# A change to a kernel

A Trainium2 kernel in Tile for eight cores. Each change is traced through the code before it is run; then its result is given, and at the end why.

## The inputs

From the reference program:

~~~python
D_MODEL = 1024
BATCH = 1
SEQ = 512
DEPTH = 1
N_HEADS = 8
HEAD_DIM = 64
ATTN_WIDTH = N_HEADS * HEAD_DIM
MOBA_BLOCK = 256
MOBA_TOPK = 3
MOBA_Q_CHUNK = 64
POOL_WINDOWS = (2, 4, 8, 16)
POOL_GROUPS = len(POOL_WINDOWS)
POOL_WIDTH = D_MODEL // 2
POOL_GROUP_WIDTH = POOL_WIDTH // POOL_GROUPS
N_BRANCHES = 2
IN_WIDTH = 3 * ATTN_WIDTH + POOL_WIDTH + N_BRANCHES * D_MODEL
REL_BUCKETS = 32
REL_MAX_DIST = 128
N_EXPERT_GROUPS = 4
EXPERTS_PER_GROUP = 8
N_EXPERTS = N_EXPERT_GROUPS * EXPERTS_PER_GROUP
EXPERT_TOPK = 2
D_EXPERT = D_MODEL // 2
N_MOD = 6
EPS = 1e-6
NEG_INF = -1e30
kernel_name = "hybrid_moba_pool_hmoe_adaln_block"
_drawn_inputs = setup_float32
def setup_float32(seed: int = 0) -> dict:
    key = jax.random.key(0)
    ks = jax.random.split(key, 22)
    f32 = jnp.float32
    D = D_MODEL
    PGW = POOL_GROUP_WIDTH
    def nrm(k, shape, s):
        return jax.random.normal(k, shape, f32) * s
    return {
        "x": nrm(ks[0], (BATCH, SEQ, D), 1.0),
        "c": nrm(ks[1], (BATCH, D), 1.0),
        "w_ada": nrm(ks[2], (DEPTH, D, N_MOD * D), 0.5 * D ** -0.5),
        "b_ada": nrm(ks[3], (DEPTH, N_MOD * D), 0.02),
        "norm1_g": 1.0 + nrm(ks[4], (DEPTH, D), 0.05),
        "w_in": nrm(ks[5], (DEPTH, D, IN_WIDTH), D ** -0.5),
        "b_gate": nrm(ks[6], (DEPTH, N_BRANCHES * D), 0.02),
        "rel_bias": nrm(ks[7], (REL_BUCKETS, N_HEADS), 0.5),
        "pool_w": nrm(ks[8], (DEPTH, POOL_GROUPS, PGW, PGW), PGW ** -0.5),
        "pool_scale": 1.0 + nrm(ks[9], (DEPTH, POOL_WIDTH), 0.1),
        "w_branch_attn": nrm(ks[10], (DEPTH, ATTN_WIDTH, D), ATTN_WIDTH ** -0.5),
        "w_branch_pool": nrm(ks[11], (DEPTH, POOL_WIDTH, D), POOL_WIDTH ** -0.5),
        "w_out": nrm(ks[12], (DEPTH, D, D), D ** -0.5),
        "norm2_g": 1.0 + nrm(ks[13], (DEPTH, D), 0.05),
        "w_router_group": nrm(ks[14], (DEPTH, D, N_EXPERT_GROUPS), D ** -0.5),
        "b_router_group": nrm(ks[15], (DEPTH, N_EXPERT_GROUPS), 0.01),
        "w_router_expert": nrm(ks[16], (DEPTH, D, N_EXPERTS), D ** -0.5),
        "b_router_expert": nrm(ks[17], (DEPTH, N_EXPERTS), 0.01),
        "w_expert_gate": nrm(ks[18], (DEPTH, N_EXPERTS, D, D_EXPERT), D ** -0.5),
        "w_expert_up": nrm(ks[19], (DEPTH, N_EXPERTS, D, D_EXPERT), D ** -0.5),
        "w_expert_down": nrm(ks[20], (DEPTH, N_EXPERTS, D_EXPERT, D), D_EXPERT ** -0.5),
        "norm_f_g": 1.0 + nrm(ks[21], (D,), 0.05),
    }
def setup_float32(seed=0):
    import zlib
    import numpy as np
    out = dict(_drawn_inputs(seed))
    spreads = {}
    factors = {'b_ada': 3.203,
     'norm1_g': 4.895,
     'b_gate': 8.0,
     'rel_bias': 4.289,
     'pool_scale': 3.345,
     'norm2_g': 3.212,
     'b_router_group': 26.183,
     'b_router_expert': 8.0}
    for name, (base, spread) in spreads.items():
        noise = np.random.default_rng([zlib.crc32(name.encode()), seed]).standard_normal(out[name].shape)
        drawn = base * np.exp(spread * noise) if base else spread * noise
        out[name] = jnp.asarray(drawn.astype(out[name].dtype))
    for name, factor in factors.items():
        out[name] = (out[name] * factor).astype(out[name].dtype)
    return out
def setup_inputs():
    return {k: jnp.asarray(v).astype(jnp.bfloat16) for k, v in setup_float32(0).items()}
~~~

## The kernel

This version passes the check below.

~~~python
import math
import numpy as np
import concourse.bass as bass
from concourse import mybir
DT = mybir.dt
F32, BF, FH = DT.float32, DT.bfloat16, DT.float16
AF = mybir.ActivationFunctionType
ALU = mybir.AluOpType
AX = mybir.AxisListType
GRP = [list(range(8))]
C = 64
def input_shard_spec():
    e = (None, ("core_a", "core_b", "hbm"), None, None)
    return {"w_expert_gate": e, "w_expert_up": e, "w_expert_down": e}
def _bucket(n):
    n = np.maximum(n, 0)
    nf = np.maximum(n, 1).astype(np.float32)
    large = 16 + (np.log(nf / np.float32(16)) / np.float32(math.log(8.0)) * np.float32(16)).astype(np.int32)
    return np.where(n < 16, n, np.minimum(large, 31))
def _consts():
    c = {}
    oh = np.zeros((32, 512), np.float32)
    m = np.arange(512)
    oh[_bucket(511 - m), m] = 1.0
    c["onehot"] = oh
    band = np.zeros((8, 128, 288), np.float32)
    sl, tl = np.arange(128)[:, None], np.arange(144)[None, :]
    for r in range(8):
        w = (2, 4, 8, 16)[r // 2]
        inw = ((tl >= sl) & (tl - sl < w)).astype(np.float32)
        eye = (tl == sl).astype(np.float32)
        band[r, :, 0:144] = inw / np.minimum(tl + 1, w) - eye
        band[r, :, 144:288] = inw / w - eye
    c["band"] = band
    return c
def kernel(tc, ins, outs):
    nc = tc.nc
    out = outs[0]
    V, A, G, PE, SP = nc.vector, nc.scalar, nc.gpsimd, nc.tensor, nc.sync
    pid = nc.partition_id()
    import ml_dtypes
    cs = _consts()
    dr = {"onehot": nc.inline_tensor(cs["onehot"].astype(ml_dtypes.bfloat16), name="c_onehot")}
    dr["band"] = nc.inline_tensor(cs["band"].reshape(1024, 288).astype(np.float16), name="c_band")
    rsc = nc.dram_tensor("rsc", [640], BF)
    from contextlib import ExitStack
    st = ExitStack()
    with st:
        st.enter_context(tc.manual_schedule())
        cpool = st.enter_context(tc.sbuf_pool(name="cpool", bufs=1))
        xpool = st.enter_context(tc.sbuf_pool(name="xpool", bufs=1))
        psp = st.enter_context(tc.psum_pool(name="psp", bufs=8))
        def ps(dt=F32, tag="ps"):
            return psp.tile([128, 512 if dt == F32 else 1024], dt, name=tag, tag=tag, bufs={"ps": 5, "s": 3}[tag])
        def ct(shape, dt, name, pool=None):
            return (pool or cpool).tile(shape, dt, name=name)
        def open_cc(outs_, n):
            es = ExitStack()
            cc = es.enter_context(tc.collective(replica_groups=GRP, shared_outs=[o[:] for o in outs_], sems=n))
            return es, cc
        def send(cc, j, dst, src, pat, form="rearrange", **kw):
            inc = cc.remote_dma_broadcast_einops(dst[:], src[:], remote_sem=cc.sems[j], **{form: pat}, **kw)
            cc.wait_inc(cc.sems[j], inc, acquire=[dst[:]])
        e1 = ExitStack()
        wp = st.enter_context(tc.sbuf_pool(name="wp", bufs=1))
        early = e1.enter_context(tc.sbuf_pool(name="early", bufs=1))
        SYNC = mybir.DependencyInfo(mybir.DependencyClass.Sync, mybir.DependencyReason.DATA)
        chain, named = [], []
        def after(inst, on):
            tc.add_manual_dep(inst.ins, on.ins.name, SYNC, reason="load order")
        def big(dst, src, depth=3):
            i = SP.dma_start(out=dst, in_=src)
            chain.append(i)
            if len(chain) > depth:
                after(i, chain[-1 - depth])
            named.append(i)
            return i
        def pieces(dst, src, n, q, depth=3):
            w = n // q
            for h in range(q):
                big(dst[:, w * h:w * h + w], src[:, w * h:w * h + w], depth)
        def row128(ap):
            return ap.rearrange("(a b) -> a b", b=128)
        adaA = early.tile([128, 8, 256], BF, name="adaA", tag="ap")
        adav = ins["w_ada"][0, :, bass.ds(pid * 256, 256)].rearrange("(k p) n -> p k n", p=128)
        for h in range(2):
            SP.dma_start(out=adaA[:, 4 * h:4 * h + 4], in_=adav[:, 4 * h:4 * h + 4])
        crow = early.tile([8, 128], BF, name="crow")
        A.dma_start(out=crow[:], in_=row128(ins["c"][0]))
        rows = early.tile([128, 128], BF, name="rows")
        V.memset(rows[:], 0.0)
        A.dma_start(out=rows[8:56, :], in_=row128(ins["b_ada"][0]))
        A.dma_start(out=rows[56:64, :], in_=row128(ins["norm1_g"][0]))
        onehot = early.tile([32, 512], BF, name="onehot")
        A.dma_start(out=onehot[:], in_=dr["onehot"][:, :])
        relb = early.tile([32, 1], BF, name="relb")
        SP.dma_start(out=relb[:], in_=ins["rel_bias"][:, bass.ds(pid, 1)])
        x_sb = early.tile([128, 4, 1024], BF, name="x_sb", tag="xw")
        xv = ins["x"][0].rearrange("(t p) f -> p t f", p=128)
        pieces(x_sb, xv, 4, 2)
        one1 = early.tile([1, 8], F32, name="one1")
        V.memset(one1[:], 0.0)
        A.activation(one1[:], one1[:], AF.Tanh)
        wqk = early.tile([128, 8, 4, 64], BF, name="wqk")
        wv = ins["w_in"][0].rearrange("(k p) (w n) -> p k w n", p=128, w=8)
        for w in range(4):
            chain.append(SP.dma_start(out=wqk[:, :, w, :], in_=wv[:, :, w, bass.ds(pid * 64, 64)]))
        wz = early.tile([128, 8, 256], BF, name="wz")
        adaB = wp.tile([128, 8, 512], BF, name="adaB", tag="adaB")
        def loads1a():
            for b in range(2):
                big(wz[:, :, 128 * b:128 * b + 128], ins["w_in"][0, :, 2048 + 1024 * b:3072 + 1024 * b][:, bass.ds(pid * 128, 128)].rearrange("(k p) n -> p k n", p=128))
        def loads1b():
            av = ins["w_ada"][0, :, 2048:6144][:, bass.ds(pid * 512, 512)].rearrange("(k p) n -> p k n", p=128)
            for h in range(2):
                big(adaB[:, 4 * h:4 * h + 4], av[:, 4 * h:4 * h + 4])
        wr = ct([128, 8, 36], BF, "wr")
        brow = ct([64, 36], BF, "brow")
        pwb = wp.tile([64, 8, 128], BF, name="pwb")
        wbp = wp.tile([128, 4, 128], BF, name="wbp")
        wba = wp.tile([128, 4, 128], BF, name="wba")
        wo = wp.tile([128, 8, 1024], BF, name="wo")
        band = early.tile([128, 2, 144], FH, name="band")
        rowb = early.tile([128, 128], BF, name="rowb")
        G.memset(rowb[:], 0.0)
        def loads2():
            SP.dma_start(out=band[:], in_=dr["band"][bass.ds(pid * 128, 128), :].rearrange("p (a b) -> p a b", a=2))
            SP.dma_start(out=rowb[64:72, :], in_=row128(ins["norm2_g"][0]))
            SP.dma_start(out=rowb[72:80, :], in_=row128(ins["norm_f_g"]))
            SP.dma_start(out=rowb[80:84, :], in_=row128(ins["pool_scale"][0]))
            for b in range(2):
                SP.dma_start(out=rowb[84 + b:85 + b, :], in_=ins["b_gate"][0:1, 1024 * b:1024 * b + 1024][:, bass.ds(pid * 128, 128)])
            SP.dma_start(out=pwb[:], in_=ins["pool_w"][0].rearrange("g (h p) n -> p (g h) n", p=64))
            big(wbp[:], ins["w_branch_pool"][0, :, bass.ds(pid * 128, 128)].rearrange("(g q) n -> q g n", q=128))
            big(wba[:], ins["w_branch_attn"][0, :, bass.ds(pid * 128, 128)].rearrange("(q t) n -> q t n", t=4))
            SP.dma_start(out=wr[:, :, 0:4], in_=ins["w_router_group"][0].rearrange("(k p) n -> p k n", p=128))
            SP.dma_start(out=wr[:, :, 4:36], in_=ins["w_router_expert"][0].rearrange("(k p) n -> p k n", p=128))
            SP.dma_start(out=brow[:, 0:4], in_=ins["b_router_group"][0:1, :].broadcast_to([64, 4]))
            SP.dma_start(out=brow[:, 4:36], in_=ins["b_router_expert"][0:1, :].broadcast_to([64, 32]))
            pieces(wo, ins["w_out"][0].rearrange("(k q) n -> q k n", q=128), 8, 8, 4)
        EW = {}
        def load_gu(e, pool):
            g = pool.tile([128, 8, 512], BF, name="eg%d" % e)
            u = pool.tile([128, 8, 512], BF, name="eu%d" % e)
            d = pool.tile([128, 4, 1024], BF, name="ed%d" % e)
            pieces(g, ins["w_expert_gate"][0, e].rearrange("(k p) n -> p k n", p=128), 8, 4, 4)
            pieces(u, ins["w_expert_up"][0, e].rearrange("(k p) n -> p k n", p=128), 8, 4, 4)
            EW[e] = (g, u, d)
        def load_down(e, h):
            hs = slice(512 * h, 512 * h + 512)
            pieces(EW[e][2][:, :, hs], ins["w_expert_down"][0, e].rearrange("(k p) n -> p k n", p=128)[:, :, hs], 4, 2, 4)
        mAg = ct([128, 8, 2], F32, "mAg")
        esA, ccA = open_cc([mAg], 1)
        onesb = ct([128, 128], BF, "onesb")
        G.memset(onesb[:], 1.0)
        ident = ct([128, 128], BF, "ident")
        G.affine_select(ident[:], onesb[:], pattern=[[-1, 128]], compare_op=ALU.is_equal, fill=0.0, base=0, channel_multiplier=1)
        flip = early.tile([128, 128], BF, name="flip")
        G.affine_select(flip[:], onesb[:], pattern=[[1, 128]], compare_op=ALU.is_equal, fill=0.0, base=-127, channel_multiplier=1)
        epsc = ct([128, 1], F32, "epsc")
        G.memset(epsc[:], 1e-6)
        nh = ct([128, 4], F32, "nh")
        G.memset(nh[:], -0.5)
        onesf = ct([128, 128], F32, "onesf")
        G.memset(onesf[:], 1.0)
        identf = ct([128, 128], F32, "identf")
        G.tensor_copy(identf[:], ident[:])
        identh = ct([128, 128], FH, "identh")
        G.tensor_copy(identh[:], ident[:])
        qcol = early.tile([128, 1], F32, name="qcol")
        G.memset(qcol[0:64, :], 0.125)
        G.memset(qcol[64:128, :], 1.0)
        wrm = ct([128, 512], BF, "wrm")
        G.memset(wrm[:], 0.0)
        def warm(n):
            w = ps()
            for i in range(n):
                PE.matmul(w[:], lhsT=wrm[:, 0:128], rhs=wrm[:], start=True, stop=True)
        cp_ = ps(BF)
        PE.transpose(cp_[:, 0:8], crow[:], ident[0:8, 0:8])
        cth = early.tile([128, 8], F32, name="cth")
        A.activation(cth[:], cp_[:, 0:8], AF.Tanh, scale=0.5)
        V.tensor_scalar(cth[:], cth[:], 0.5, 0.5, op0=ALU.mult, op1=ALU.add)
        ca = early.tile([128, 8], F32, name="ca")
        V.tensor_tensor(ca[:], cth[:], cp_[:, 0:8], op=ALU.mult)
        ch = early.tile([128, 8, 2], BF, name="ch")
        V.tensor_copy(ch[:, :, 0], ca[:])
        V.tensor_tensor(ch[:, :, 1], ca[:], ch[:, :, 0], op=ALU.subtract)
        def ada(wt, n, name):
            p = ps()
            first = True
            for k in range(8):
                for j in range(n):
                    PE.matmul(p[:, 2 * j:2 * j + 2], lhsT=wt(k)[:, 128 * j:128 * j + 128], rhs=ch[:, k, :], start=first, stop=(k == 7 and j == n - 1), skip_group_check=True)
                    first = False
            m = early.tile([128, n], F32, name=name)
            V.tensor_reduce(m[:], p[:, 0:2 * n].rearrange("p (n t) -> p n t", t=2), axis=AX.X, op=ALU.add)
            return m
        mA = ada(lambda k: adaA[:, k], 2, "mA")
        send(ccA, 0, mAg, mA, "R p f -> S p R f", form="repeat")
        esA.close()
        mBg = ct([128, 8, 4], F32, "mBg")
        dG = wp.tile([64, 8, 512], FH, name="dG")
        oG = wp.tile([128, 4, 512], FH, name="oG")
        mx_ = wp.tile([128, 16, 64], FH, name="mx_")
        xT = early.tile([128, 8, 512], BF, name="xT")
        ss = early.tile([128, 4], F32, name="ss")
        sqj = early.tile([128, 1024], BF, name="sqj", tag="sw")
        def xt(h, kh):
            tp = ps(BF)
            for kk in range(4):
                for t in range(2):
                    PE.transpose(tp[:, kk * 256 + t * 128:kk * 256 + t * 128 + 128], x_sb[:, 2 * h + t, (4 * kh + kk) * 128:(4 * kh + kk) * 128 + 128], ident[:])
            V.tensor_copy(xT[:, 4 * kh:4 * kh + 4, 256 * h:256 * h + 256], tp[:].rearrange("p (a b) -> p a b", a=4))
        def sqa(t):
            A.activation(sqj[:], x_sb[:, t, :], AF.Square, accum_out=ss[:, t:t + 1])
        rs = early.tile([128, 4], F32, name="rs")
        dgs = []
        def rms(t0_, t1_):
            G.tensor_scalar(ss[:, t0_:t1_], ss[:, t0_:t1_], 1.0 / 1024, 1e-6, op0=ALU.mult, op1=ALU.add)
            G.tensor_tensor(rs[:, t0_:t1_], ss[:, t0_:t1_], nh[:, t0_:t1_], op=ALU.pow)
            for t in range(t0_, t1_):
                dg = early.tile([128, 128], F32, name="dg%d" % t, tag="dg", bufs=4)
                G.tensor_scalar(dg[:], identf[:], rs[:, t:t + 1], None, op0=ALU.mult)
                dgs.append(dg)
        rp = ps()
        PE.matmul(rp[0:1, 0:512], lhsT=relb[:], rhs=onehot[:], start=True, stop=True)
        rrow = early.tile([1, 640], BF, name="rrow")
        G.memset(rrow[:], -1e30)
        V.tensor_copy(rrow[:, 0:512], rp[0:1, 0:512])
        xt(0, 0)
        sqa(0)
        xt(0, 1)
        sqa(1)
        rms(0, 2)
        vtp = ps(BF)
        PE.transpose(vtp[:, 0:128], rows[:], ident[:])
        xt(1, 0)
        vt = ct([128, 128], F32, "vt")
        V.tensor_copy(vt[:], vtp[:, 0:128])
        xt(1, 1)
        sqa(2)
        sqa(3)
        rms(2, 4)
        tb = early.tile([128, 512], BF, name="tb")
        SP.dma_start(out=rsc[:].rearrange("(a b) -> a b", a=1), in_=rrow[:])
        loads1a()
        SP.dma_start(out=tb[:], in_=bass.AP(rsc, 0, [[1, 128], [1, 512]]))
        loads1b()
        loads2()
        n0 = len(named)
        for e in range(3):
            load_gu(e, xpool)
        modA = ct([128, 16], F32, "modA")
        V.tensor_tensor(modA[:], mAg[:].rearrange("p r n -> p (r n)"), vt[:, 8:24], op=ALU.add)
        a1 = ct([128, 8], F32, "a1")
        V.scalar_tensor_tensor(a1[:], modA[:, 8:16], 1.0, vt[:, 56:64], op0=ALU.add, op1=ALU.mult)
        sh = early.tile([128, 8, 2], BF, name="sh")
        V.tensor_copy(sh[:, :, 0], modA[:, 0:8])
        V.tensor_tensor(sh[:, :, 1], modA[:, 0:8], sh[:, :, 0], op=ALU.subtract)
        warm(6)
        wh = early.tile([128, 8, 512], FH, name="wh", tag="xw")
        wl = early.tile([128, 8, 256], FH, name="wl", tag="sw")
        for k in range(8):
            wk = wqk[:, k].rearrange("p a b -> p (a b)")
            A.activation(wh[:, k, 0:256], wk, AF.Copy, scale=a1[:, k:k + 1])
            V.scalar_tensor_tensor(wl[:, k, :], wk, a1[:, k:k + 1], wh[:, k, 0:256], op0=ALU.mult, op1=ALU.subtract)
        for k in range(8):
            G.tensor_scalar(wh[:, k, 256:512], wz[:, k, :], a1[:, k:k + 1], None, op0=ALU.mult)
        bc = early.tile([128, 4], F32, name="bc")
        def biases(b0):
            bp = ps()
            first = True
            for b in (b0, b0 + 1):
                for k in range(8):
                    w = wqk[:, k].rearrange("p a b -> p (a b)")[:, 128 * b:128 * b + 128] if b < 2 else wz[:, k, 128 * b - 256:128 * b - 128]
                    PE.matmul(bp[:, 2 * b:2 * b + 2], lhsT=w, rhs=sh[:, k, :], start=first, stop=(b != b0 and k == 7), skip_group_check=True)
                    first = False
            V.tensor_reduce(bc[:, b0:b0 + 2], bp[:, 2 * b0:2 * b0 + 4].rearrange("p (n t) -> p n t", t=2), axis=AX.X, op=ALU.add)
        biases(0)
        V.tensor_tensor(bc[:, 0:1], bc[:, 0:1], qcol[:], op=ALU.mult)
        rbq = early.tile([128, 512], F32, name="rbq")
        rbc = early.tile([128, 512], F32, name="rbc")
        def proj_mm(p, b, two, k0=0, k1=8):
            for k in range(k0, k1):
                for w in ((wh, wl) if two else (wh,)):
                    PE.matmul(p[:], lhsT=w[:, k, 128 * b:128 * b + 128], rhs=xT[:, k, :], start=(k == 0 and w is wh), stop=(k == 7 and w is ((wh, wl) if two else (wh,))[-1]))
        def proj_ev(p, b):
            t = early.tile([128, 512], F32, name="t%d" % b, tag="t", bufs=2)
            V.tensor_tensor(t[:], p[:], (rbq if b == 0 else rbc)[:], op=ALU.mult)
            return t
        p0 = ps()
        proj_mm(p0, 0, True, 0, 2)
        rb = ps(tag="s")
        for t in range(4):
            PE.matmul(rb[:, t * 128:t * 128 + 128], lhsT=onesf[:], rhs=dgs[t][:], start=True, stop=True)
        A.activation(rbq[:], rb[:], AF.Copy, scale=qcol[:])
        proj_mm(p0, 0, True, 2, 8)
        A.copy(rbc[:], rb[:])
        t0 = proj_ev(p0, 0)
        QS = early.tile([128, 512], FH, name="QS")
        KS = early.tile([128, 512], FH, name="KS")
        KL = early.tile([64, 512], FH, name="KL")
        A.activation(KS[64:128, :], t0[64:128, :], AF.Identity, bias=bc[64:128, 0:1])
        A.activation(QS[0:64, :], t0[0:64, :], AF.Identity, bias=bc[0:64, 0:1])
        V.tensor_copy(KS[0:64, :], KS[64:128, :])
        V.scalar_tensor_tensor(KL[:], t0[64:128, :], bc[64:128, 0:1], KS[64:128, :], op0=ALU.add, op1=ALU.subtract)
        for qs in (slice(384, 512), slice(0, 384)):
            V.scalar_tensor_tensor(QS[64:128, qs], t0[0:64, qs], bc[0:64, 0:1], QS[0:64, qs], op0=ALU.add, op1=ALU.subtract)
        p1 = ps()
        proj_mm(p1, 1, True, 0, 6)
        esB, ccB = open_cc([mBg, dG, oG, mx_], 4)
        PT = early.tile([128, 4, 512], FH, name="PT", tag="ap")
        sP, sS = {}, {}
        def att_s(i):
            n = 128 * (i + 1)
            s = ps(tag="s")
            qs = slice(128 * i, 128 * i + 128)
            PE.matmul(s[:, 0:n], lhsT=flip[:], rhs=tb[:, 512 - n:512], start=True, stop=False)
            PE.matmul(s[:, 0:n], lhsT=QS[:, qs], rhs=KS[:, 0:n], start=False, stop=False)
            PE.matmul(s[:, 0:n], lhsT=QS[0:64, qs], rhs=KL[:, 0:n], start=False, stop=True)
            return s
        def att_p(i, s):
            n = 128 * (i + 1)
            mx = early.tile([128, 1], F32, name="mx%d" % i)
            V.tensor_reduce(mx[:], s[:, 0:n], axis=AX.X, op=ALU.max, negate=True)
            P = early.tile([128, 512], FH, name="P%d" % i, tag="P", bufs=2)
            sm = early.tile([128, 1], F32, name="sm%d" % i)
            A.activation(P[:, 0:n], s[:, 0:n], AF.Exp, bias=mx[:], accum_out=sm[:])
            sP[i], sS[i] = P, sm
        def att_t(i):
            n = 128 * (i + 1)
            tp = ps(FH)
            for k in range(i + 1):
                PE.transpose(tp[:, 128 * k:128 * k + 128], sP[i][:, 128 * k:128 * k + 128], identh[:])
            V.reciprocal(sS[i][:], sS[i][:])
            (V.tensor_copy if i in (3, 0) else A.copy)(PT[:, 0:i + 1, 128 * i:128 * i + 128], tp[:, 0:n].rearrange("p (k q) -> p k q", q=128))
        oR = early.tile([128, 4, 64], FH, name="oR")
        oT = early.tile([64, 512], FH, name="oT")
        def att_o(i, op_):
            for k in range(i + 1):
                PE.matmul(op_[:, 64 * i:64 * i + 64], lhsT=PT[:, k, 128 * i:128 * i + 128], rhs=vS[:, k, 0:64], start=(k == 0), stop=(k == i))
            V.tensor_scalar(oR[:, i, :], op_[:, 64 * i:64 * i + 64], sS[i][:], None, op0=ALU.mult)
        s3 = att_s(3)
        att_p(3, s3)
        s2 = att_s(2)
        proj_mm(p1, 1, True, 6, 8)
        att_p(2, s2)
        t1 = proj_ev(p1, 1)
        s1 = att_s(1)
        pg2 = ps()
        vuT = early.tile([128, 512], FH, name="vuT")
        A.activation(vuT[:], t1[:], AF.Identity, bias=bc[:, 1:2])
        att_p(1, s1)
        att_t(3)
        s0 = att_s(0)
        proj_mm(pg2, 3, False, 0, 2)
        vp = ps(FH)
        for t in range(4):
            PE.transpose(vp[:, 128 * t:128 * t + 128], vuT[:, 128 * t:128 * t + 128], identh[:])
        vS = early.tile([128, 4, 128], FH, name="vS")
        A.copy(vS[:].rearrange("p a b -> p (a b)"), vp[:, 0:512])
        att_p(0, s0)
        att_t(2)
        proj_mm(pg2, 3, False, 2, 4)
        dp = ps()
        for j in range(4):
            n = 144 if j < 3 else 128
            PE.matmul(dp[0:64, 128 * j:128 * j + n], lhsT=vS[:, j, 64:128], rhs=band[:, min(j, 1), 0:n], start=(j == 0), stop=(j == 3), skip_group_check=True)
        dm = early.tile([64, 512], FH, name="dm")
        V.tensor_copy(dm[:], dp[0:64, :])
        send(ccB, 1, dG, dm, "R p f -> S p R f", form="repeat")
        att_t(1)
        op_ = ps()
        att_o(3, op_)
        vtq = ps(BF)
        PE.transpose(vtq[:, 0:128], rowb[:], ident[:])
        vt2 = ct([128, 128], F32, "vt2")
        V.tensor_copy(vt2[:], vtq[:, 0:128])
        mB = ada(lambda k: adaB[:, k], 4, "mB")
        att_o(2, op_)
        att_t(0)
        att_o(1, op_)
        att_o(0, op_)
        oTp = ps(FH)
        for i in (3, 2, 1, 0):
            PE.transpose(oTp[0:64, 128 * i:128 * i + 128], oR[:, i, :], identh[:])
        V.tensor_copy(oT[:], oTp[0:64, 0:512])
        send(ccB, 2, oG, oT, "R (p t) f -> S (R p) t f", form="repeat", sizes=dict(t=4))
        proj_mm(pg2, 3, False, 4, 8)
        biases(2)
        V.tensor_tensor(bc[:, 2:4], bc[:, 2:4], vt2[:, 84:86], op=ALU.add)
        V.tensor_scalar(bc[:, 2:4], bc[:, 2:4], 0.5, None, op0=ALU.mult)
        send(ccB, 0, mBg, mB, "R p f -> S p R f", form="repeat")
        gt = early.tile([128, 2, 512], F32, name="gt")
        pl = early.tile([128, 4, 512], FH, name="pl", tag="pl")
        yp = ps(tag="s")
        for g in range(4):
            pp = ps()
            for h in range(2):
                PE.matmul(pp[:], lhsT=pwb[:, 2 * g + h, :], rhs=dG[:, 2 * g + h, :], start=(h == 0), stop=(h == 1))
            if g % 2:
                V.tensor_scalar(pl[:, g, :], pp[:], vt2[:, 80 + g:81 + g], None, op0=ALU.mult)
            else:
                A.activation(pl[:, g, :], pp[:], AF.Copy, scale=vt2[:, 80 + g:81 + g])
        for b in (3, 2):
            p = pg2 if b == 3 else ps()
            if b == 2:
                proj_mm(p, b, False)
            t = proj_ev(p, b)
            A.activation(gt[:, b - 2, :], t[:], AF.Tanh, scale=0.5, bias=bc[:, b:b + 1])
        for g in range(4):
            PE.matmul(yp[:], lhsT=wbp[:, g, :], rhs=pl[:, g, :], start=(g == 0), stop=(g == 3))
        mp = early.tile([128, 512], F32, name="mp")
        V.scalar_tensor_tensor(mp[:], gt[:, 1, :], 1.0, yp[:], op0=ALU.add, op1=ALU.mult)
        mi = early.tile([128, 512], F32, name="mi")
        mhl = early.tile([128, 2, 512], FH, name="mhl")
        hss = [slice(256 * h, 256 * h + 256) for h in range(2)]
        for hs in hss:
            ya = ps()
            for t in range(4):
                PE.matmul(ya[:, hs], lhsT=wba[:, t, :], rhs=oG[:, t, hs], start=(t == 0), stop=(t == 3))
            V.scalar_tensor_tensor(mi[:, hs], gt[:, 0, hs], 1.0, ya[:, hs], op0=ALU.add, op1=ALU.mult)
            V.tensor_tensor(mi[:, hs], mi[:, hs], mp[:, hs], op=ALU.add)
            A.activation(mhl[:, 0, hs], mi[:, hs], AF.Copy, scale=0.5)
        for hs in hss:
            V.scalar_tensor_tensor(mhl[:, 1, hs], mi[:, hs], 0.5, mhl[:, 0, hs], op0=ALU.mult, op1=ALU.subtract)
        send(ccB, 3, mx_, mhl, "R p t (S c) -> S p (R t) c")
        esB.close()
        modB = ct([128, 32], F32, "modB")
        V.tensor_tensor(modB[:], mBg[:].rearrange("p r n -> p (r n)"), vt[:, 24:56], op=ALU.add)
        a2 = ct([128, 8], F32, "a2")
        V.scalar_tensor_tensor(a2[:], modB[:, 16:24], 1.0, vt2[:, 64:72], op0=ALU.add, op1=ALU.mult)
        gate1, shift2, gate2 = modB[:, 0:8], modB[:, 8:16], modB[:, 24:32]
        sb = ct([128, 8, 2], BF, "sb")
        V.tensor_copy(sb[:, :, 0], shift2)
        V.tensor_tensor(sb[:, :, 1], shift2, sb[:, :, 0], op=ALU.subtract)
        bw = ps()
        for m in range(8):
            for j in range(2):
                PE.matmul(bw[0:64, 0:36], lhsT=sb[:, m, j:j + 1].broadcast_to([128, 64]), rhs=wr[:, m, :], start=(m + j == 0), stop=(m + j == 8))
        brow2 = ct([64, 36], F32, "brow2")
        V.tensor_tensor(brow2[:], bw[0:64, 0:36], brow[:], op=ALU.add)
        xo = ct([128, 8, 64], F32, "xo")
        G.tensor_copy(xo[:], xT[:, :, bass.ds(pid * 64, 64)])
        tri = ct([128, 128], BF, "tri")
        G.affine_select(tri[:], onesb[:], pattern=[[1, 128]], compare_op=ALU.is_gt, fill=0.0, base=0, channel_multiplier=-1)
        iota = ct([128, C], FH, "iota")
        G.iota(iota[:], pattern=[[1, C]], base=0, channel_multiplier=0, allow_small_or_imprecise_dtypes=True)
        sel = ct([128, 16], BF, "sel")
        with nc.allow_low_precision("0/1 values"):
            V.tensor_reduce(sel[:], ident[:].rearrange("p (a j) -> p j a", j=16), axis=AX.X, op=ALU.add)
        warm(5)
        e1.close()
        x3pool = st.enter_context(tc.sbuf_pool(name="x3pool", bufs=1, reuse_waits="tile"))
        load_gu(3, x3pool)
        for h in range(2):
            for e in range(4):
                load_down(e, h)
        e1 = ExitStack()
        early = e1.enter_context(tc.sbuf_pool(name="mid", bufs=1, reuse_waits="tile"))
        xo1 = [ps() for q in range(4)]
        first = [True] * 4
        for h in range(2):
            for m in range(8):
                q = m // 2
                for k in range(4 * h, 4 * h + 4):
                    for j in range(2):
                        PE.matmul(xo1[q][:, 64 * (m % 2):64 * (m % 2) + 64], lhsT=wo[:, k, 128 * m:128 * m + 128], rhs=mx_[:, 2 * k + j, :], start=first[q], stop=(h == 1 and m % 2 == 1 and k == 7 and j == 1), skip_group_check=True)
                        first[q] = False
        h2r = wp.tile([128, 4, 1024], BF, name="h2r", tag="adaB")
        cr = ct([128, 4, 33], F32, "cr")
        esC, ccC = open_cc([h2r, cr], 2)
        x1 = ct([128, 8, 64], F32, "x1")
        sq = early.tile([128, 8, 64], BF, name="sq")
        xh_ = early.tile([128, 8, 64], BF, name="xh_")
        xl_ = early.tile([128, 8, 64], BF, name="xl_")
        xaf = early.tile([128, 8, 64], F32, name="xaf")
        for q in range(4):
            ms = slice(2 * q, 2 * q + 2)
            for m in (2 * q, 2 * q + 1):
                V.scalar_tensor_tensor(x1[:, m], xo1[q][:, 64 * (m % 2):64 * (m % 2) + 64], gate1[:, m:m + 1], xo[:, m], op0=ALU.mult, op1=ALU.add)
            b = [128, 2, 64]
            if q < 2:
                V.tensor_tensor(xh_[:, ms], x1[:, ms], a2[:, ms].unsqueeze(2).broadcast_to(b), op=ALU.mult)
            else:
                for m in (2 * q, 2 * q + 1):
                    A.activation(xh_[:, m], x1[:, m], AF.Copy, scale=a2[:, m:m + 1])
            A.activation(sq[:, ms], x1[:, ms], AF.Square)
            G.tensor_tensor(xaf[:, ms], x1[:, ms], a2[:, ms].unsqueeze(2).broadcast_to(b), op=ALU.mult)
            G.tensor_tensor(xl_[:, ms], xaf[:, ms], xh_[:, ms], op=ALU.subtract)
        htp = [ps(BF, tag="s"), ps(BF)]
        s2p = ps(tag="s")
        for m in range(8):
            PE.transpose(htp[m // 4][0:64, 128 * (m % 4):128 * (m % 4) + 128], xh_[:, m, :], ident[:])
        hrow = early.tile([64, 1024], BF, name="hrow")
        V.tensor_copy(hrow[:, 0:512], htp[0][0:64, 0:512])
        A.copy(hrow[:, 512:1024], htp[1][0:64, 0:512])
        send(ccC, 0, h2r, hrow, "R (p t) f -> S (R p) t f", form="repeat", sizes=dict(t=4))
        for m in range(8):
            PE.matmul(s2p[0:64, 0:1], lhsT=sq[:, m, :], rhs=onesb[:, 0:1], start=(m == 0), stop=(m == 7))
        lg = ps(tag="s")
        i = 0
        for d in (xh_, xl_):
            for m in range(8):
                PE.matmul(lg[0:64, 0:36], lhsT=d[:, m, :], rhs=wr[:, m, :], start=(i == 0), stop=(i == 15))
                i += 1
        g2row = ct([128, 1024], F32, "g2row")
        for h in range(2):
            gp = ps()
            for m in range(4):
                dg = early.tile([128, 128], F32, name="gdg%d" % (4 * h + m), tag="gdg", bufs=4)
                G.tensor_scalar(dg[:], identf[:], gate2[:, 4 * h + m:4 * h + m + 1], None, op0=ALU.mult)
                PE.matmul(gp[:, 128 * m:128 * m + 128], lhsT=onesf[:], rhs=dg[:], start=True, stop=True)
            A.copy(g2row[:, 512 * h:512 * h + 512], gp[:])
        warm(8)
        r2 = early.tile([64, 1], F32, name="r2")
        V.tensor_scalar(r2[:], s2p[0:64, 0:1], 1.0 / 1024, 1e-6, op0=ALU.mult, op1=ALU.add)
        cmb = early.tile([64, 33], F32, name="cmb")
        G.tensor_tensor(cmb[:, 32:33], r2[:], nh[0:64, 0:1], op=ALU.pow)
        z = early.tile([64, 36], F32, name="z")
        V.scalar_tensor_tensor(z[:], lg[0:64, 0:36], cmb[:, 32:33], brow2[:], op0=ALU.mult, op1=ALU.add)
        gm = early.tile([64, 1], F32, name="gm")
        V.tensor_reduce(gm[:], z[:, 0:4], axis=AX.X, op=ALU.max, negate=True)
        pen = early.tile([64, 4], F32, name="pen")
        V.tensor_scalar(pen[:], z[:, 0:4], gm[:], 0.0, op0=ALU.add, op1=ALU.is_lt)
        ge = early.tile([64, 4], F32, name="ge")
        gs = early.tile([64, 1], F32, name="gs")
        A.activation(ge[:], z[:, 0:4], AF.Exp, bias=gm[:], accum_out=gs[:])
        zm = early.tile([64, 4, 8], F32, name="zm")
        V.scalar_tensor_tensor(zm[:], pen[:].unsqueeze(2).broadcast_to([64, 4, 8]), -1e30, z[:, 4:36].rearrange("p (g e) -> p g e", g=4), op0=ALU.mult, op1=ALU.add)
        zmf = zm[:].rearrange("p g e -> p (g e)")
        nm = early.tile([64, 1], F32, name="nm")
        V.tensor_reduce(nm[:], zmf, axis=AX.X, op=ALU.max, negate=True)
        m8 = early.tile([64, 8], F32, name="m8")
        V.max(m8[:], zmf)
        V.reciprocal(gs[:], gs[:])
        ee = early.tile([64, 32], F32, name="ee")
        A.activation(ee[:], zmf, AF.Exp, bias=nm[:])
        den = early.tile([64, 1], F32, name="den")
        em = early.tile([64, 32], F32, name="em")
        V.scalar_tensor_tensor(em[:], zmf, m8[:, 1:2], ee[:], op0=ALU.is_ge, op1=ALU.mult, accum_out=den[:])
        V.reciprocal(den[:], den[:])
        V.tensor_scalar(cmb[:, 0:32], em[:], den[:], gs[:], op0=ALU.mult, op1=ALU.mult)
        send(ccC, 1, cr, cmb, "R (p t) f -> S (R p) t f", form="repeat", sizes=dict(t=4))
        esC.close()
        after(named[n0 + 22], ccC.last_trigger)
        x1h = ct([128, 8, 64], BF, "x1h")
        x1l = ct([128, 8, 64], BF, "x1l")
        G.tensor_copy(x1h[:], x1[:])
        G.tensor_tensor(x1l[:], x1[:], x1h[:], op=ALU.subtract)
        w4 = ct([128, 4, 4], F32, "w4")
        mk = ct([128, 4, 4], BF, "mk")
        V.tensor_scalar(mk[:], cr[:, :, bass.ds(pid * 4, 4)], 0.0, None, op0=ALU.is_gt)
        cp = ps()
        for t in range(4):
            for j in range(t + 1):
                PE.matmul(cp[:, 4 * t:4 * t + 4], lhsT=(tri if j == t else onesb)[:], rhs=mk[:, j, :], start=(j == 0), stop=(j == t))
        pos = ct([128, 16], F32, "pos")
        off = ct([128, 16], F32, "off")
        V.tensor_scalar(off[:], mk[:].rearrange("p t e -> p (t e)"), -4096.0, 4096.0, op0=ALU.mult, op1=ALU.add)
        V.tensor_tensor(pos[:], cp[:, 0:16], off[:], op=ALU.add)
        G.tensor_copy(w4[:], cr[:, :, bass.ds(pid * 4, 4)])
        e1.close()
        lp = st.enter_context(tc.sbuf_pool(name="late", bufs=1, reuse_waits="tile"))
        ydn = [lp.tile([128, 4, 512], BF, name="ydn%d" % i, tag="ydn%d" % i) for i in range(2)]
        S = lp.tile([128, 4, 2, 2, C], FH, name="S")
        SW = lp.tile([128, 4, 2, 2, C], BF, name="SW")
        xg = lp.tile([128, 8, 256], BF, name="xg")
        for r in range(2):
            for t in range(4):
                for e in range(2):
                    c = 4 * t + 2 * r + e
                    V.tensor_scalar(S[:, t, r, e], iota[:], pos[:, c:c + 1], cr[:, t, 32:33], op0=ALU.is_equal, op1=ALU.mult)
        for r in range(2):
            for t in range(4):
                for e in range(2):
                    c = 4 * t + 2 * r + e
                    G.tensor_scalar(SW[:, t, r, e], iota[:], pos[:, c:c + 1], w4[:, t, 2 * r + e:2 * r + e + 1], op0=ALU.is_equal, op1=ALU.mult)
        for r in range(2):
            for h in range(2):
                p = ps()
                for m in range(4):
                    for t in range(4):
                        PE.matmul(p[:, 128 * m:128 * m + 128], lhsT=h2r[:, t, 512 * h + 128 * m:512 * h + 128 * m + 128], rhs=S[:, t, r].rearrange("p e c -> p (e c)"), start=(t == 0), stop=(t == 3))
                if h == 0:
                    V.tensor_tensor(xg[:, 0:4, 128 * r:128 * r + 128], p[:].rearrange("p (m c) -> p m c", m=4), shift2[:, 0:4].unsqueeze(2).broadcast_to([128, 4, 128]), op=ALU.add)
                else:
                    for m in range(4):
                        A.activation(xg[:, 4 + m, 128 * r:128 * r + 128], p[:, 128 * m:128 * m + 128], AF.Identity, bias=shift2[:, 4 + m:5 + m])
        yr = [lp.tile([128, 2, 512], BF, name="yr%d" % i) for i in range(4)]
        esD, ccD = open_cc(yr, 4)
        yS = lp.tile([128, 2, 1024], BF, name="yS")
        acts = {}
        def gate_up(e):
            p = ps(tag="s")
            first = True
            for o, wt in ((0, EW[e][0]), (256, EW[e][1])):
                for f in range(4):
                    for k in range(8):
                        PE.matmul(p[:, o + C * f:o + C * f + C], lhsT=wt[:, k, 128 * f:128 * f + 128], rhs=xg[:, k, C * e:C * e + C], start=first, stop=(o > 0 and f == 3 and k == 7), skip_group_check=True)
                        first = False
            th = lp.tile([128, 4 * C], F32, name="th%d" % e, tag="th", bufs=2)
            A.activation(th[:], p[:, 0:4 * C], AF.Tanh, scale=0.5)
            sg = lp.tile([128, 4 * C], F32, name="sg%d" % e, tag="sg", bufs=2)
            V.scalar_tensor_tensor(sg[:], th[:], 1.0, p[:, 0:4 * C], op0=ALU.add, op1=ALU.mult)
            ac = lp.tile([128, 4, C], BF, name="ac%d" % e)
            V.scalar_tensor_tensor(ac[:].rearrange("p f c -> p (f c)"), sg[:], 0.5, p[:, 256:512], op0=ALU.mult, op1=ALU.mult)
            acts[e] = ac
        def down(pr, h):
            p = ps()
            for e in (2 * pr, 2 * pr + 1):
                lo = C * (e % 2)
                for f in range(4):
                    PE.matmul(p[lo:lo + C, :], lhsT=acts[e][:, f, :], rhs=EW[e][2][:, f, 512 * h:512 * h + 512], start=(f == 0), stop=(f == 3))
            V.tensor_tensor(yS[:, pr, 512 * h:512 * h + 512], p[:], g2row[:, 512 * h:512 * h + 512], op=ALU.mult)
        gate_up(0)
        ST = lp.tile([128, 2, 512], BF, name="ST")
        for pr in range(2):
            tp = ps(BF)
            for t in range(4):
                PE.transpose(tp[:, 128 * t:128 * t + 128], SW[:, t, pr].rearrange("p e c -> p (e c)"), ident[:])
            A.copy(ST[:, pr, :], tp[:, 0:512])
        gate_up(1)
        gate_up(2)
        gate_up(3)
        rq = lp.tile([64, 1], F32, name="rq")
        A.activation(rq[:], epsc[0:64, :], AF.Sqrt)
        yT = []
        for q in range(4):
            y = ps(tag="s" if q < 3 else "ps")[:, 0:128].rearrange("p (m t c) -> p m t c", m=2, t=4)
            for j, d in enumerate((x1h, x1l)):
                PE.matmul(y, lhsT=ident[:], rhs=d[:, 2 * q:2 * q + 2, :].rearrange("p m (c t) -> p m t c", t=4), start=(j == 0), stop=False, skip_group_check=True)
            yT.append(y)
        def comb(h):
            hs = slice(512 * h, 512 * h + 512)
            for t in range(4):
                cb = ps()
                for pr in range(2):
                    PE.matmul(cb[:], lhsT=ST[:, pr, 128 * t:128 * t + 128], rhs=yS[:, pr, hs], start=(pr == 0), stop=(pr == 1))
                (V.tensor_copy if t % 2 == 0 else A.copy)(ydn[h][:, t, :], cb[:])
                if t % 2:
                    j = 2 * h + t // 2
                    send(ccD, j, yr[j], ydn[h][:, t - 1:t + 1], "R (S p) t f -> S (R p) t f")
        down(0, 0)
        down(1, 0)
        down(0, 1)
        down(1, 1)
        comb(0)
        comb(1)
        esD.close()
        sq2 = lp.tile([128, 8, 64], BF, name="sq2")
        xf = lp.tile([128, 8, 64], BF, name="xf")
        s3p = ps()
        fp = [ps(BF) for h in range(2)]
        for h in range(2):
            for q in (2 * h, 2 * h + 1):
                for t in range(4):
                    for m in range(2):
                        f = 128 * (2 * (q % 2) + m)
                        PE.matmul(yT[q][:, m, t, :], lhsT=yr[2 * h + t // 2][:, t % 2, f:f + 128], rhs=sel[:], start=False, stop=(t == 3 and m == 1), skip_group_check=True)
            for q in (2 * h, 2 * h + 1):
                A.activation(sq2[:, 2 * q:2 * q + 2].rearrange("p m (c t) -> p m t c", t=4), yT[q], AF.Square)
            for q in (2 * h + 1, 2 * h):
                V.tensor_tensor(xf[:, 2 * q:2 * q + 2].rearrange("p m (c t) -> p m t c", t=4), yT[q], vt2[:, 72 + 2 * q:74 + 2 * q].unsqueeze(2).unsqueeze(3).broadcast_to([128, 2, 4, 16]), op=ALU.mult)
            for m in range(4 * h, 4 * h + 4):
                PE.matmul(s3p[0:64, 0:1], lhsT=sq2[:, m, :], rhs=onesb[:, 0:1], start=(m == 0), stop=(m == 7))
            for m in (2, 3, 0, 1):
                PE.transpose(fp[h][0:64, 128 * m:128 * m + 128], xf[:, 4 * h + m, :], ident[:])
        r3 = lp.tile([64, 1], F32, name="r3")
        A.activation(r3[:], s3p[0:64, 0:1], AF.Sqrt, scale=1.0 / 1024, bias=epsc[0:64, :])
        V.reciprocal(r3[:], r3[:])
        ov = out[0].rearrange("(q t) f -> q t f", t=4)
        fa = [lp.tile([128, 4, 512], BF, name="fa%d" % h, tag="ydn%d" % h) for h in range(2)]
        esE, ccE = open_cc(fa, 2)
        for h in range(2):
            hs = slice(512 * h, 512 * h + 512)
            fo = lp.tile([64, 512], BF, name="fo%d" % h)
            if h == 0:
                V.tensor_scalar(fo[:], fp[h][0:64, 0:512], r3[:], None, op0=ALU.mult)
            else:
                A.activation(fo[:], fp[h][0:64, 0:512], AF.Copy, scale=r3[:])
            send(ccE, h, fa[h], fo, "R (p t) f -> S (R p) t f", form="repeat", sizes=dict(t=4))
        esE.close()
        for h in range(2):
            SP.dma_start(out=ov[:, :, 512 * h:512 * h + 512], in_=fa[h][:])
~~~

## The check

Each version is built for the chip and then run in the instruction-level simulator with its race detector on. The run must end, and the outputs must be finite and agree with the reference within bounds. A version can fail by a data race, a semaphore race, a deadlock, NaN or inf, wrong values, a read of memory that it has not written, or a refusal by the build. The simulator fills memory that was never written with NaN and refuses most reads of bytes that still belong to an earlier tile. Tile gives a tile its slot at its first write; tiles of one tag take their slots in the order in which the code first writes them, while other ready work may be reordered; a deadlock over slots is found when the kernel is built.

## Change 1, to the kernel above

~~~diff
--- before.py
+++ after.py
@@ -373,21 +373,25 @@
         att_t(1)
         op_ = ps()
         att_o(3, op_)
+        proj_mm(pg2, 3, False, 4, 8)
+        att_o(2, op_)
+        att_t(0)
+        pg1 = ps()
+        proj_mm(pg1, 2, False, 0, 2)
+        att_o(1, op_)
+        att_o(0, op_)
+        proj_mm(pg1, 2, False, 2, 4)
+        oTp = ps(FH)
+        for i in (3, 2, 1, 0):
+            PE.transpose(oTp[0:64, 128 * i:128 * i + 128], oR[:, i, :], identh[:])
+        V.tensor_copy(oT[:], oTp[0:64, 0:512])
+        send(ccB, 2, oG, oT, "R (p t) f -> S (R p) t f", form="repeat", sizes=dict(t=4))
+        proj_mm(pg1, 2, False, 4, 8)
         vtq = ps(BF)
         PE.transpose(vtq[:, 0:128], rowb[:], ident[:])
         vt2 = ct([128, 128], F32, "vt2")
         V.tensor_copy(vt2[:], vtq[:, 0:128])
         mB = ada(lambda k: adaB[:, k], 4, "mB")
-        att_o(2, op_)
-        att_t(0)
-        att_o(1, op_)
-        att_o(0, op_)
-        oTp = ps(FH)
-        for i in (3, 2, 1, 0):
-            PE.transpose(oTp[0:64, 128 * i:128 * i + 128], oR[:, i, :], identh[:])
-        V.tensor_copy(oT[:], oTp[0:64, 0:512])
-        send(ccB, 2, oG, oT, "R (p t) f -> S (R p) t f", form="repeat", sizes=dict(t=4))
-        proj_mm(pg2, 3, False, 4, 8)
         biases(2)
         V.tensor_tensor(bc[:, 2:4], bc[:, 2:4], vt2[:, 84:86], op=ALU.add)
         V.tensor_scalar(bc[:, 2:4], bc[:, 2:4], 0.5, None, op0=ALU.mult)
@@ -404,9 +408,7 @@
             else:
                 A.activation(pl[:, g, :], pp[:], AF.Copy, scale=vt2[:, 80 + g:81 + g])
         for b in (3, 2):
-            p = pg2 if b == 3 else ps()
-            if b == 2:
-                proj_mm(p, b, False)
+            p = pg2 if b == 3 else pg1
             t = proj_ev(p, b)
             A.activation(gt[:, b - 2, :], t[:], AF.Tanh, scale=0.5, bias=bc[:, b:b + 1])
         for g in range(4):
@@ -427,6 +429,7 @@
             V.scalar_tensor_tensor(mhl[:, 1, hs], mi[:, hs], 0.5, mhl[:, 0, hs], op0=ALU.mult, op1=ALU.subtract)
         send(ccB, 3, mx_, mhl, "R p t (S c) -> S p (R t) c")
         esB.close()
+        warm(8)
         modB = ct([128, 32], F32, "modB")
         V.tensor_tensor(modB[:], mBg[:].rearrange("p r n -> p (r n)"), vt[:, 24:56], op=ALU.add)
         a2 = ct([128, 8], F32, "a2")
@@ -469,7 +472,7 @@
                         PE.matmul(xo1[q][:, 64 * (m % 2):64 * (m % 2) + 64], lhsT=wo[:, k, 128 * m:128 * m + 128], rhs=mx_[:, 2 * k + j, :], start=first[q], stop=(h == 1 and m % 2 == 1 and k == 7 and j == 1), skip_group_check=True)
                         first[q] = False
         h2r = wp.tile([128, 4, 1024], BF, name="h2r", tag="adaB")
-        cr = ct([128, 4, 33], F32, "cr")
+        cr = ct([128, 4, 32], F32, "cr")
         esC, ccC = open_cc([h2r, cr], 2)
         x1 = ct([128, 8, 64], F32, "x1")
         sq = early.tile([128, 8, 64], BF, name="sq")
@@ -493,10 +496,6 @@
         s2p = ps(tag="s")
         for m in range(8):
             PE.transpose(htp[m // 4][0:64, 128 * (m % 4):128 * (m % 4) + 128], xh_[:, m, :], ident[:])
-        hrow = early.tile([64, 1024], BF, name="hrow")
-        V.tensor_copy(hrow[:, 0:512], htp[0][0:64, 0:512])
-        A.copy(hrow[:, 512:1024], htp[1][0:64, 0:512])
-        send(ccC, 0, h2r, hrow, "R (p t) f -> S (R p) t f", form="repeat", sizes=dict(t=4))
         for m in range(8):
             PE.matmul(s2p[0:64, 0:1], lhsT=sq[:, m, :], rhs=onesb[:, 0:1], start=(m == 0), stop=(m == 7))
         lg = ps(tag="s")
@@ -505,21 +504,17 @@
             for m in range(8):
                 PE.matmul(lg[0:64, 0:36], lhsT=d[:, m, :], rhs=wr[:, m, :], start=(i == 0), stop=(i == 15))
                 i += 1
-        g2row = ct([128, 1024], F32, "g2row")
-        for h in range(2):
-            gp = ps()
-            for m in range(4):
-                dg = early.tile([128, 128], F32, name="gdg%d" % (4 * h + m), tag="gdg", bufs=4)
-                G.tensor_scalar(dg[:], identf[:], gate2[:, 4 * h + m:4 * h + m + 1], None, op0=ALU.mult)
-                PE.matmul(gp[:, 128 * m:128 * m + 128], lhsT=onesf[:], rhs=dg[:], start=True, stop=True)
-            A.copy(g2row[:, 512 * h:512 * h + 512], gp[:])
         warm(8)
         r2 = early.tile([64, 1], F32, name="r2")
         V.tensor_scalar(r2[:], s2p[0:64, 0:1], 1.0 / 1024, 1e-6, op0=ALU.mult, op1=ALU.add)
-        cmb = early.tile([64, 33], F32, name="cmb")
-        G.tensor_tensor(cmb[:, 32:33], r2[:], nh[0:64, 0:1], op=ALU.pow)
+        G.tensor_tensor(r2[:], r2[:], nh[0:64, 0:1], op=ALU.pow)
+        hrow = early.tile([64, 1024], BF, name="hrow")
+        V.tensor_scalar(hrow[:, 0:512], htp[0][0:64, 0:512], r2[:], None, op0=ALU.mult)
+        A.activation(hrow[:, 512:1024], htp[1][0:64, 0:512], AF.Copy, scale=r2[:])
+        send(ccC, 0, h2r, hrow, "R (p t) f -> S (R p) t f", form="repeat", sizes=dict(t=4))
+        cmb = early.tile([64, 32], F32, name="cmb")
         z = early.tile([64, 36], F32, name="z")
-        V.scalar_tensor_tensor(z[:], lg[0:64, 0:36], cmb[:, 32:33], brow2[:], op0=ALU.mult, op1=ALU.add)
+        V.scalar_tensor_tensor(z[:], lg[0:64, 0:36], r2[:], brow2[:], op0=ALU.mult, op1=ALU.add)
         gm = early.tile([64, 1], F32, name="gm")
         V.tensor_reduce(gm[:], z[:, 0:4], axis=AX.X, op=ALU.max, negate=True)
         pen = early.tile([64, 4], F32, name="pen")
@@ -541,10 +536,18 @@
         em = early.tile([64, 32], F32, name="em")
         V.scalar_tensor_tensor(em[:], zmf, m8[:, 1:2], ee[:], op0=ALU.is_ge, op1=ALU.mult, accum_out=den[:])
         V.reciprocal(den[:], den[:])
-        V.tensor_scalar(cmb[:, 0:32], em[:], den[:], gs[:], op0=ALU.mult, op1=ALU.mult)
+        V.tensor_scalar(cmb[:], em[:], den[:], gs[:], op0=ALU.mult, op1=ALU.mult)
         send(ccC, 1, cr, cmb, "R (p t) f -> S (R p) t f", form="repeat", sizes=dict(t=4))
         esC.close()
         after(named[n0 + 22], ccC.last_trigger)
+        g2row = ct([128, 1024], F32, "g2row")
+        for h in range(2):
+            gp = ps()
+            for m in range(4):
+                dg = early.tile([128, 128], F32, name="gdg%d" % (4 * h + m), tag="gdg", bufs=4)
+                V.tensor_scalar(dg[:], identf[:], gate2[:, 4 * h + m:4 * h + m + 1], None, op0=ALU.mult)
+                PE.matmul(gp[:, 128 * m:128 * m + 128], lhsT=onesf[:], rhs=dg[:], start=True, stop=True)
+            A.copy(g2row[:, 512 * h:512 * h + 512], gp[:])
         x1h = ct([128, 8, 64], BF, "x1h")
         x1l = ct([128, 8, 64], BF, "x1l")
         G.tensor_copy(x1h[:], x1[:])
@@ -564,19 +567,16 @@
         e1.close()
         lp = st.enter_context(tc.sbuf_pool(name="late", bufs=1, reuse_waits="tile"))
         ydn = [lp.tile([128, 4, 512], BF, name="ydn%d" % i, tag="ydn%d" % i) for i in range(2)]
-        S = lp.tile([128, 4, 2, 2, C], FH, name="S")
+        S = lp.tile([128, 4, 2, 2, C], BF, name="S")
         SW = lp.tile([128, 4, 2, 2, C], BF, name="SW")
+        posv = pos[:].rearrange("p (t r e) -> p t r e", t=4, r=2)
+        w4v = w4[:].rearrange("p t (r e) -> p t r e", r=2)
         xg = lp.tile([128, 8, 256], BF, name="xg")
+        bs = [128, 4, 2, C]
         for r in range(2):
-            for t in range(4):
-                for e in range(2):
-                    c = 4 * t + 2 * r + e
-                    V.tensor_scalar(S[:, t, r, e], iota[:], pos[:, c:c + 1], cr[:, t, 32:33], op0=ALU.is_equal, op1=ALU.mult)
+            V.tensor_tensor(S[:, :, r], iota[:].unsqueeze(1).unsqueeze(1).broadcast_to(bs), posv[:, :, r].unsqueeze(3).broadcast_to(bs), op=ALU.is_equal)
         for r in range(2):
-            for t in range(4):
-                for e in range(2):
-                    c = 4 * t + 2 * r + e
-                    G.tensor_scalar(SW[:, t, r, e], iota[:], pos[:, c:c + 1], w4[:, t, 2 * r + e:2 * r + e + 1], op0=ALU.is_equal, op1=ALU.mult)
+            G.tensor_tensor(SW[:, :, r], S[:, :, r], w4v[:, :, r].unsqueeze(3).broadcast_to(bs), op=ALU.mult)
         for r in range(2):
             for h in range(2):
                 p = ps()
~~~

### Trace

1. The hunks in order.
   - Attention tail: the second half of `proj_mm(pg2, 3, ...)` moves up. A new `pg1` (tag "ps") is filled in pieces, and `vtq`, `vt2` and `mB` move behind the `oG` send.
   - Gate loop: `p` becomes `pg2` or `pg1`.
   - `warm(8)` after `esB.close()`: one "ps" tile.
   - `cr` goes from 33 to 32 columns.
   - `hrow` and its send move after `r2` and are scaled by it. `cmb` loses a column, and `z` reads `r2`.
   - `g2row` moves after `esC.close()`, with `dg` now built on V.
   - `S` becomes BF and is built by two V `tensor_tensor` calls. `SW` is built by two G `tensor_tensor` calls from `S`.

2. "ps" has five slots. Could the long-lived `pg1` exhaust them? `pg2` already outlives `tp`, `vp`, `tp`, `dp`, `tp` and `op_`, more than five allocations, so slots must come from free ones and not from a fixed rotation. At `oTp` the possible holders are `pg2`, `op_`, `tp` of `att_t(0)`, `pg1` and `oTp`: five.
   - `vtq` then needs one back. `tp` of `att_t(0)` is released by its V copy, which precedes the last `oR` scalings on V and waits only on earlier PE transposes.
   - `ada`'s `p` takes `op_`'s slot after the `oR` reads, and `bp` takes `oTp`'s or `vtq`'s after V copies.
   - The four `pp` tiles run with `pg2` and `pg1` held, leaving three slots, each freed by its own A or V read.
   No wait points to a later instruction.

3. Do the split groups keep their sums? `pg1` gets k=0..1 with `start=(k == 0 and w is wh)`, then 2..3, then 4..7 with stop at k=7. `pg2` gets 0..1, 2..3, 4..7 likewise. The matmuls between them write `op_`, `oTp` or other banks. By the Trainium skill's PSUM page a starting matmul clears bits only in its own bank and quadrants, so neither partial sum is touched. In `op_` each `att_o(i)` finishes its columns before the next start, as the loop over `k` shows.

4. Operands of the moved work: `proj_mm(pg1, 2, ...)` reads `wh[:, k, 256:384]`, written by the G loop long before, and `xT`. `vt2` is next read in the `bc[:, 2:4]` add after `biases(2)`, below its new write. The gate loop reads `rbc`, and `bc[:, 2:4]` after the 0.5 scaling. All producers precede their readers.

5. `warm(8)` after `esB.close()`: its tile has no reader and `wrm` was set early. Both `ya` tiles were read by V before `mhl`, so a slot comes free, then `bw` takes another. `warm(8)` itself reads nothing that the collective brings.

6. Tag "s" has three slots. `htp[0]` is now held until the late `hrow` read. Its neighbours are `s2p` and `lg`: exactly three. Is a fourth requested before release? `warm(8)` uses "ps", `gp` uses "ps", `cp` uses "ps"; the next "s" is `gate_up(0)`, after all three are read. `yp` was read into `mp`. In "ps", `xo1` holds four and `htp[1]` the fifth. The warm tile needs `xo1[0]` free, and V's `x1` operations, which feed `xh_` and precede the transposes, free it. No cycle.

7. Is `r2` whole before `hrow`? V writes `r2` from `s2p`, G overwrites it by pow, then V and A read it; Tile orders these by access on `r2`. `htp` has 64 partitions and `r2` is [64,1], so shapes match. Reading BF from PSUM on V and A is legal, and outputs go to SBUF.
   The algebra: formerly S carried 1/rms per token row from `cr` column 32; now the row of `h2r` carries it, so `h2r`·S is equal. The extra bf16 rounding of `hrow` is about 2^-9 relative, before an `xg` that is bf16 anyway. Routing uses `lg` and `r2`, unrounded by this path.

8. `cr` with 32 columns: `bass.ds(pid * 4, 4)` ends at 32 for pid 7. `cmb` is [64,32], fully written by the final `tensor_scalar`, and the send shapes agree: R·p = 8·16, t = 4, f = 32. Column 32 has no remaining reader: `S` and `z` both changed. Both ccC sends keep indices 0 and 1.

9. `after(named[n0 + 22], ccC.last_trigger)`: 24 pieces follow `n0`, so index 22 is a late `eu2` piece. Does anything feeding the trigger lie behind it on SP? The new chain is `s2p`, `r2`, `hrow`, `cmb`; its weights `wr` and `brow` were loaded in `loads2`, ahead. The delayed `hrow` send therefore does not close a loop.

10. `g2row`: `gdg` has four slots for eight tiles. V writes dg4 after PE's matmul 0 has read dg0; PE needs only dg0 and a free bank for it. `gate2`, `identf` and `onesf` are ready. The block stands before `e1.close()`, so the mid pool still exists, and late tiles wait per tile. `mk` follows on V and waits for `cr`, with no work needed by the collective behind it.

11. New `S`: `S[:, :, r]` is [128,4,2,64] with free steps 256, 64, 1. `iota` has steps 0, 0, 1; `posv[:, :, r]` has 4, 1, 0. Are three free dimensions legal on `tensor_tensor`? The Trainium skill's scalar-operand page gives that layout three 3-D patterns, and the kernel's `xf` multiply already uses [128,2,4,16] with three unmergeable free dimensions. Index check: t=3, r=1, e=1 gives column 15 = 4·3+2+1, as before. Unselected tokens have pos at least 4096, never equal to 0..63. Both inputs start at partition 0.

12. `SW` on G: all operands in SBUF, dtypes BF and F32. `w4v` last index (t=3,r=1,e=1) is element 15. S is exactly 0 or 1, so `SW` is the former weight. S and SW keep two bytes per element; no tile grows, and `S` is written before both `SW` and the PE reads.

13. Forecast: no fault found. The riskiest access is `htp[0]` held beside `s2p` and `lg` with three "s" slots; it closes because `hrow`'s reads depend only on `s2p` and precede the next "s" tile in `gate_up(0)`. The residual risk is a builder rule about the broadcast operands on G.

Verdict before the run: it passes the check (chance of passing: 88 in 100).

### Result

The version passed the check.

## Why change 1 passed

A near version produced NaN or inf:

~~~text
concourse.bass_interp.WorkerFailure: Worker process crashed during simulation: 1 (exit code 1), 2 (exit code 1), 3 (exit code 1), 4 (exit code 1), 5 (exit code 1), 6 (exit code 1), 7 (exit code 1), 8 (exit code 1)
Worker 1 raised bass_rust.NonfiniteError: ps_565 has 8192 nan elements, 25%
(The other workers' errors are in this exception's `raised`, and on stderr.)
~~~

From that version to this one:

~~~diff
--- before.py
+++ after.py
@@ -375,4 +375,5 @@
         att_o(3, op_)
         proj_mm(pg2, 3, False, 4, 8)
+        att_o(2, op_)
         att_t(0)
         pg1 = ps()
@@ -392,5 +393,4 @@
         V.tensor_copy(vt2[:], vtq[:, 0:128])
         mB = ada(lambda k: adaB[:, k], 4, "mB")
-        att_o(2, op_)
         biases(2)
         V.tensor_tensor(bc[:, 2:4], bc[:, 2:4], vt2[:, 84:86], op=ALU.add)
~~~

The place that the near run tests is the reordered attention tail. The four transposes into `oTp` read `oR[:, i, :]` for `i in (3, 2, 1, 0)`. Each slice has one writer, the last line of `att_o(i, op_)`: `V.tensor_scalar(oR[:, i, :], ...)`. In this version `att_o(3)`, `att_o(2)`, `att_o(1)` and `att_o(0)` all precede the transposes; the line that keeps slice 2 right is `att_o(2, op_)` between `proj_mm(pg2, 3, False, 4, 8)` and `att_t(0)`.

The near version differs only in that line, which stood after `mB`, behind the transposes. Slice 2 of `oR` was then read before any write, and the simulator's fill is NaN. The count fits: slice 2 fills `oTp[0:64, 256:384]`, 64 × 128 = 8192 elements, and `oTp[0:64, 0:512]`, read by the copy to `oT`, holds 32768, of which 8192 is 25%. So `ps_565` is likely `oTp`; the message does not name it in the code's terms.

The deciding rule comes from the code's order and from the check's statement that unwritten memory holds NaN: Tile orders a read after writes already issued, not after a later one. In the kernel before the change all four calls also stood ahead of `oTp`.

The trace in hindsight. The forecast was right, but no step tested the point the near run exposes. Step 4 says "All producers precede their readers", which is true, yet it lists `wh`, `xT`, `vt2`, `rbc` and `bc`, not the four `oR` slices.

Step 5, "Both `ya` tiles were read by V before `mhl`": the first half of `mhl[:, 0, hs]` is written before the second `ya` is read. Step 9, "24 pieces follow `n0`": 24 + 8 + 16 = 48 at that line; index 22 is still the third `eu2` piece. Step 7, "`htp` has 64 partitions": each `htp` tile has 128, and the slice read, `[0:64, 0:512]`, has 64. Step 13, "`hrow`'s reads depend only on `s2p`": they also wait for the transposes that write `htp`, which stand earlier in the code, so the conclusion holds.

Step 2's slot assignments are partly a guess. The pass settles for the simulator the slot doubts of steps 2 and 6 and step 13's broadcast doubt on G; no chip run is shown.

To carry over. When calls that each write one slice of a tile are reordered around a loop that reads all its slices, check that every slice's writer still stands ahead of that loop.
